# A change to a kernel

A Trainium2 kernel in Tile. Each change is traced through the code before it is run; then its result is given, and at the end why.

## The inputs

From the reference program:

~~~python
D_MODEL = 1024
BATCH = 1
SEQ = 512
DEPTH = 2
N_HEADS = 16
HEAD_DIM = D_MODEL // N_HEADS
D_FF = ((8 * D_MODEL // 3 + 127) // 128) * 128
CONV_WIDTH = 3
CHUNK = 64
Q_BLOCK = 128
N_A_LAYERS = DEPTH // 2
N_B_LAYERS = DEPTH - N_A_LAYERS
RMS_EPS = 1e-6
FORGET_BIAS = 3.0
kernel_name = "yoco_stickbreak_fox_convffn"
_drawn_inputs = setup_inputs
def setup_inputs(seed: int = 0) -> dict:
    key = jax.random.key(seed)
    ks = jax.random.split(key, 20)
    D, F, H = D_MODEL, D_FF, N_HEADS
    def w(k, shape, fan_in):
        return jax.random.normal(k, shape, jnp.float32) * fan_in ** -0.5
    def gain(k, shape):
        return 1.0 + 0.1 * jax.random.normal(k, shape, jnp.float32)
    return {
        "x": jax.random.normal(ks[0], (BATCH, SEQ, D), jnp.float32),
        "sb_pre_g": gain(ks[1], (N_A_LAYERS, D)),
        "sb_w_qkv": w(ks[2], (N_A_LAYERS, D, 3 * D), D),
        "sb_w_o": w(ks[3], (N_A_LAYERS, D, D), D),
        "sb_post_g": gain(ks[4], (N_A_LAYERS, D)),
        "kv_norm_g": gain(ks[5], (D,)),
        "w_kvf": w(ks[6], (D, 2 * D + H), D),
        "b_f": FORGET_BIAS + 0.5 * jax.random.normal(ks[7], (H,), jnp.float32),
        "fox_pre_g": gain(ks[8], (N_B_LAYERS, D)),
        "fox_w_q": w(ks[9], (N_B_LAYERS, D, D), D),
        "fox_w_o": w(ks[10], (N_B_LAYERS, D, D), D),
        "fox_post_g": gain(ks[11], (N_B_LAYERS, D)),
        "ffn_pre_g": gain(ks[12], (DEPTH, D)),
        "w_up": w(ks[13], (DEPTH, D, 2 * F), D),
        "conv_w": w(ks[14], (DEPTH, CONV_WIDTH, 2 * F), CONV_WIDTH),
        "conv_b": 0.02 * jax.random.normal(ks[15], (DEPTH, 2 * F), jnp.float32),
        "w_down": w(ks[16], (DEPTH, F, D), F),
        "ffn_post_g": gain(ks[17], (DEPTH, D)),
    }
def setup_inputs(seed=0):
    import zlib
    import numpy as np
    out = dict(_drawn_inputs(seed))
    spreads = {}
    factors = {}
    for name, (base, spread) in spreads.items():
        noise = np.random.default_rng([zlib.crc32(name.encode()), seed]).standard_normal(out[name].shape)
        drawn = base * np.exp(spread * noise) if base else spread * noise
        out[name] = __import__('jax').numpy.asarray(drawn.astype(out[name].dtype))
    for name, factor in factors.items():
        out[name] = (out[name] * factor).astype(out[name].dtype)
    return out
~~~

## The kernel

This version passes the check below.

~~~python
from contextlib import ExitStack
import concourse.bass as bass
import concourse.tile as tile
from concourse import mybir
from concourse.masks import make_identity
from concourse._compat import with_exitstack
F32 = mybir.dt.float32
F32R = mybir.dt.float32r
AF = mybir.ActivationFunctionType
ALU = mybir.AluOpType
AX = mybir.AxisListType
P = 128
T = 512
D = 1024
KT = D // P
NB = T // P
NH = 16
HD = 64
NPAIR = NH // 2
FF = 2816
NC = FF // P
EPS = 1e-6
NEG = -1.0e30
GUARD = 2.0**60
NW = 8
EARLY = 3
POOL_ROWS = (1, 5, 7)
FILL = (4, 5)
SCALE = HD**-0.5
ZOFF = {3: 0, 2: 512, 0: 896, 1: 1024}
ZLEN = 1280
def f32(ap):
    return ap.bitcast(F32)
@with_exitstack
def tile_trunk(
    ctx: ExitStack,
    tc: tile.TileContext,
    x: bass.AP,
    sb_pre_g: bass.AP,
    sb_w_qkv: bass.AP,
    sb_w_o: bass.AP,
    sb_post_g: bass.AP,
    kv_norm_g: bass.AP,
    w_kvf: bass.AP,
    b_f: bass.AP,
    fox_pre_g: bass.AP,
    fox_w_q: bass.AP,
    fox_w_o: bass.AP,
    fox_post_g: bass.AP,
    ffn_pre_g: bass.AP,
    w_up: bass.AP,
    conv_w: bass.AP,
    conv_b: bass.AP,
    w_down: bass.AP,
    ffn_post_g: bass.AP,
    out: bass.AP,
):
    nc = tc.nc
    const = ctx.enter_context(tc.tile_pool(name="const", bufs=1))
    wp = ctx.enter_context(tc.tile_pool(name="wp", bufs=1))
    small = ctx.enter_context(tc.tile_pool(name="small", bufs=4))
    psum = ctx.enter_context(tc.tile_pool(name="psum", bufs=1, space=bass.MemoryType.PSUM))
    PS = psum.tile([P, 8, T], F32, name="PS")
    PAIRS = (4, 0, 2, 6)
    turn = {"pj": 0, "zt": 0}
    def pair_of(i):
        b = PAIRS[i % 4]
        return PS[:, b : b + 2, :]
    def bank(kind):
        b = {"pj": 4, "zt": 6}[kind] + turn[kind] % 2
        turn[kind] += 1
        return PS[:, b, :]
    ident = const.tile([P, P], F32, name="ident")
    make_identity(nc, ident)
    mask_a = const.tile([P, P], mybir.dt.bfloat16, name="mask_a")
    mask_b = const.tile([P, P], F32, name="mask_b")
    for m, op, keep, drop in ((mask_a, ALU.is_gt, 1.0, 0.0), (mask_b, ALU.is_ge, 0.0, NEG)):
        nc.gpsimd.memset(m, keep)
        nc.gpsimd.affine_select(
            out=m, in_=m, compare_op=op, fill=drop, base=0, pattern=[[-1, P]], channel_multiplier=1
        )
    mhalf = const.tile([P, 1], F32, name="mhalf")
    nc.vector.memset(mhalf, -0.5)
    H = const.tile([P, NB, D], F32, name="H")
    AH = const.tile([P, KT, T], F32R, name="AH")
    AL = const.tile([P, KT, T], F32R, name="AL")
    xf = x.rearrange("o (b p) d -> p (o b) d", p=P)
    of = out.rearrange("o (b p) d -> p (o b) d", p=P)
    cw = const.tile([P, 2, 4 * 2 * NC], F32, name="cw")
    gcol = const.tile([P, 2 * KT], F32, name="gcol")
    negb = const.tile([P, 1], F32, name="negb")
    dsel = const.tile([P, NH], F32, name="dsel")
    kind = const.tile([P, 8], F32, name="kind")
    stream = []
    made = {}
    def col_tile(w, c0, n=P, k0=0, nk=KT, g=None):
        src = w.rearrange("(k p) c -> p k c", p=P)[:, k0 : k0 + nk, c0 : c0 + n]
        return (src, nk, n, None if g is None else g + k0, nc.vector)
    def row_tile(w, k, eng=nc.vector):
        return (w[k * P : (k + 1) * P, :].rearrange("(a p) c -> p a c", p=P), 1, D, None, eng)
    def make(i):
        src, nk, n, g, eng = stream[i]
        raw = wp.tile([P, nk, n], F32, name=f"raw{i}", tag="raw", bufs=2)
        hi = wp.tile([P, nk, n], F32R, name=f"whi{i}", tag="whi", bufs=NW)
        lo = wp.tile([P, nk, n], F32R, name=f"wlo{i}", tag="wlo", bufs=NW)
        nc.sync.dma_start(raw, src)
        if g is not None:
            for k in range(nk):
                s = gcol[:, g + k : g + k + 1]
                nc.scalar.activation(hi[:, k], raw[:, k], AF.Copy, scale=s)
                nc.vector.scalar_tensor_tensor(
                    out=lo[:, k], in0=raw[:, k], scalar=s, in1=f32(hi[:, k]), op0=ALU.mult, op1=ALU.subtract
                )
            made[i] = (hi, lo)
            return
        nc.scalar.copy(hi, raw)
        h = (nk * n) // 2
        fr, fh, fl = (t.rearrange("p k c -> p (k c)") for t in (raw, f32(hi), lo))
        for s in (slice(0, h), slice(h, 2 * h)):
            eng.tensor_tensor(out=fl[:, s], in0=fr[:, s], in1=fh[:, s], op=ALU.subtract)
        made[i] = (hi, lo)
    nmade = [0]
    nused = [0]
    def ahead(n):
        while nmade[0] < min(len(stream), n):
            make(nmade[0])
            nmade[0] += 1
    def take():
        i = nused[0]
        nused[0] += 1
        ahead(i + NW)
        return made.pop(i)
    wq, wk, wv = (sb_w_qkv[0, :, j * D : (j + 1) * D] for j in range(3))
    for g in range(4):
        for pr in range(2):
            c0 = (2 * g + pr) * P
            qk = [col_tile(wq, c0), col_tile(wk, c0)]
            v = [col_tile(wv, g * 256, 256, 4 * j, 4) for j in range(2)]
            stream += qk if pr else qk + v if g else v + qk
    stream += [row_tile(sb_w_o[0], k, nc.gpsimd if k in POOL_ROWS else nc.vector) for k in range(KT)]
    def ffn_stream(l):
        s = []
        for c in range(NC):
            s += [col_tile(w_up[l], c * P), col_tile(w_up[l], FF + c * P)]
        return s + [row_tile(w_down[l], k) for k in range(NC)]
    stream += ffn_stream(0)
    for g in range(4):
        for pr in range(2):
            c0 = (2 * g + pr) * P
            qk = [col_tile(fox_w_q[0], c0, g=KT), col_tile(w_kvf, c0, g=0)]
            v = [col_tile(w_kvf, D + g * 256, 256, 4 * j, 4, g=0) for j in range(2)]
            stream += qk if pr else qk + v if g else v + qk
    stream += [row_tile(fox_w_o[0], k, nc.gpsimd if k in POOL_ROWS else nc.vector) for k in range(KT)]
    stream += ffn_stream(1)
    users = []
    def ins(i):
        return getattr(i, "ins", i)
    def act_table(name):
        with ExitStack() as stack:
            for i in users[-8:]:
                stack.enter_context(tc.issue_after(i))
            ld = nc.scalar.preload_act_table_set(name)
        return tc.issue_after(ins(ld))
    def uses_table(i):
        users.append(ins(i))
    def w_stationary(ps, w, t0=0, t1=T, m=P):
        hi, lo = w
        n = 3 * KT
        i = 0
        for k in range(KT):
            for a, b in ((hi, AH), (hi, AL), (lo, AH)):
                nc.tensor.matmul(ps, a[:, k, :m], b[:, k, t0:t1], start=i == 0, stop=i == n - 1)
                i += 1
    def rstd_of(ss):
        nc.gpsimd.tensor_scalar(ss[:, 2:3], ss[:, 0:1], 1.0 / D, EPS, op0=ALU.mult, op1=ALU.add)
        nc.gpsimd.tensor_tensor(out=ss[:, 3:4], in0=ss[:, 2:3], in1=mhalf, op=ALU.pow)
        return ss[:, 3:4]
    def pre_block(b, g, t4, junk):
        ss = small.tile([P, 4], F32, name="ss")
        nc.scalar.activation(junk, H[:, b, :], AF.Square, accum_out=ss[:, 0:1])
        r = rstd_of(ss)
        if g is None:
            nc.scalar.activation(t4, H[:, b, :], AF.Copy, scale=r)
        else:
            nc.vector.scalar_tensor_tensor(out=t4, in0=H[:, b, :], scalar=r, in1=g, op0=ALU.mult, op1=ALU.mult)
        ps = pair_of(b).rearrange("p a (k c) -> p (a k) c", c=P)
        for k in range(KT):
            nc.tensor.transpose(ps[:, k, :], t4[:, k * P : (k + 1) * P], ident)
        sl = slice(b * P, (b + 1) * P)
        nc.scalar.copy(AH[:, :, sl], ps)
        nc.vector.tensor_tensor(out=AL[:, :, sl], in0=ps, in1=f32(AH[:, :, sl]), op=ALU.subtract)
    def post_block(b, y, g, t4, junk):
        ss = small.tile([P, 4], F32, name="ss")
        nc.scalar.activation(junk, y, AF.Square, accum_out=ss[:, 0:1])
        nc.vector.tensor_tensor(out=t4, in0=y, in1=g, op=ALU.mult)
        r = rstd_of(ss)
        nc.vector.scalar_tensor_tensor(
            out=H[:, b, :], in0=t4, scalar=r, in1=H[:, b, :], op0=ALU.mult, op1=ALU.add
        )
    def finish(b, y, g, t4, junk):
        ss = small.tile([P, 4], F32, name="ss")
        for c in range(2):
            s = slice(c * 512, (c + 1) * 512)
            nc.scalar.activation(junk[:, s], y[:, c, :], AF.Square, accum_out=ss[:, c : c + 1])
            nc.vector.tensor_tensor(out=t4[:, s], in0=y[:, c, :], in1=g[:, s], op=ALU.mult)
            nc.gpsimd.tensor_scalar(
                ss[:, 2:3], ss[:, c : c + 1], 1.0 / D, ss[:, 2:3] if c else EPS, op0=ALU.mult, op1=ALU.add
            )
        nc.gpsimd.tensor_tensor(out=ss[:, 3:4], in0=ss[:, 2:3], in1=mhalf, op=ALU.pow)
        for c in range(2):
            s = slice(c * 512, (c + 1) * 512)
            nc.vector.scalar_tensor_tensor(
                out=H[:, b, s], in0=t4[:, s], scalar=ss[:, 3:4], in1=H[:, b, s], op0=ALU.mult, op1=ALU.add
            )
            nc.sync.dma_start(of[:, b, s], H[:, b, s])
    def gain(pool, g):
        t = pool.tile([P, D], F32, name="g", tag="g", bufs=2)
        nc.sync.dma_start(t, g.rearrange("(o d) -> o d", o=1).broadcast_to([P, D]))
        return t
    class Attn:
        def __init__(self, pool, fox):
            self.pool, self.fox = pool, fox
            self.oT = pool.tile([P, NPAIR, T], F32, name="oT", bufs=1)
            self.qk = {}
            self.v = {}
            self.KL = [pool.tile([P, 2, T], F32R, name=f"KL{i}", bufs=1) for i in range(2)]
            if fox:
                self.QJ = [pool.tile([P, 2, T], F32R, name=f"QJ{i}", bufs=1) for i in range(2)]
            else:
                for t in self.KL:
                    nc.gpsimd.memset(f32(t[64:128, 0, :]), 0.0)
                    nc.gpsimd.memset(f32(t[0:64, 1, :]), 0.0)
                R = pool.tile([P, ZLEN], mybir.dt.bfloat16, name="R", bufs=1)
                nc.vector.memset(R, 1.0)
                for b in range(NB):
                    e = ZOFF[b] + (b + 1) * P
                    nc.vector.memset(R[:, e - 1 : e], 0.0)
                self.R = R
        def gates(self):
            pool = self.pool
            raw = pool.tile([P, KT, NH], F32, name="fraw", tag="ot", bufs=2)
            hi = pool.tile([P, KT, 8, NH], F32R, name="fhi", tag="QS", bufs=2)
            lo = pool.tile([P, KT, 8, NH], F32R, name="flo", tag="KH", bufs=2)
            nc.sync.dma_start(raw, w_kvf.rearrange("(k p) c -> p k c", p=P)[:, :, 2 * D :])
            for k in range(KT):
                s = gcol[:, k : k + 1]
                rk = raw[:, k : k + 1, :].broadcast_to([P, 8, NH])
                nc.scalar.activation(hi[:, k], rk, AF.Copy, scale=s)
                nc.vector.scalar_tensor_tensor(
                    out=lo[:, k], in0=rk, scalar=s, in1=f32(hi[:, k]), op0=ALU.mult, op1=ALU.subtract
                )
            ps = PS[:, PAIRS[0] + 1, :]
            ws = [t.rearrange("p k r h -> p k (r h)") for t in (hi, lo)]
            for t0 in (0, T // 2):
                w_stationary(ps[:, t0 : t0 + T // 2], ws, t0, t0 + T // 2)
            e = pool.tile([P, T], F32, name="ge", tag="ot", bufs=2)
            u = pool.tile([P, T], F32, name="gu", tag="ot", bufs=2)
            c = pool.tile([P, T], F32, name="gc", tag="PH", bufs=2)
            nc.scalar.activation(e, ps, AF.Exp, scale=-1.0, bias=negb)
            nc.vector.tensor_scalar(u, ps, -1.0, negb, op0=ALU.mult, op1=ALU.add)
            nc.scalar.activation(e, e, AF.Ln, bias=1.0)
            nc.vector.scalar_tensor_tensor(out=u, in0=e, scalar=17.0, in1=u, op0=ALU.min, op1=ALU.max)
            nc.vector.memset(e, 1.0)
            nc.vector.tensor_tensor_scan(c, e, u, 0.0, ALU.mult, ALU.add)
            ch = pool.tile([P, T], F32R, name="ch", tag="PL", bufs=2)
            cl = pool.tile([P, T], F32R, name="cl", tag="PL", bufs=2)
            nc.scalar.activation(ch, c, AF.Copy, scale=-1.0)
            nc.vector.scalar_tensor_tensor(out=cl, in0=c, scalar=-1.0, in1=f32(ch), op0=ALU.mult, op1=ALU.subtract)
            ST = pool.tile([P, T], F32R, name="ST", tag="PH", bufs=2)
            MV = pool.tile([P, T], F32R, name="MV", bufs=1)
            for t, j in ((ST, 0), (MV, 2)):
                nc.vector.tensor_scalar(
                    t, f32(ch), kind[:, 2 * j : 2 * j + 1], kind[:, 2 * j + 1 : 2 * j + 2], op0=ALU.mult, op1=ALU.add
                )
                nc.vector.scalar_tensor_tensor(
                    out=t, in0=f32(cl), scalar=kind[:, 2 * j + 2 : 2 * j + 3], in1=f32(t), op0=ALU.mult, op1=ALU.add
                )
            self.MV = MV
            for t in self.QJ:
                for o, h in ((slice(64, 128), 0), (slice(0, 64), 1)):
                    nc.scalar.copy(t[o, h, :], f32(ST[o]))
        def gate_keys(self, p):
            KL = self.qk[p][3]
            for o, h in ((slice(64, 128), 0), (slice(0, 64), 1)):
                s = dsel[o, 2 * p + h : 2 * p + h + 1]
                nc.gpsimd.tensor_scalar(KL[o, h, :], f32(self.MV[o]), s, 1.0, op0=ALU.mult, op1=ALU.mult)
        def project(self, p, halves=1, banks=None):
            pool = self.pool
            QS = pool.tile([P, 2, T], F32R, name="QS", bufs=2)
            KH = pool.tile([P, 2, T], F32R, name="KH", bufs=2)
            KL = self.KL[p % 2]
            w = take()
            ps = PS[:, banks[0], :] if banks else bank("pj")
            n = T // halves
            for j in range(halves):
                w_stationary(ps[:, j * n : (j + 1) * n], w, j * n, (j + 1) * n)
            A, B = slice(0, 64), slice(64, 128)
            for s, o, h in ((A, B, 0), (B, A, 1)):
                nc.scalar.mul(QS[s, h, :], ps[s], SCALE)
                if self.fox:
                    nc.scalar.mul(self.QJ[p % 2][s, h, :], ps[s], SCALE)
                nc.vector.scalar_tensor_tensor(
                    out=QS[o, h, :], in0=ps[s], scalar=SCALE, in1=f32(QS[s, h, :]),
                    op0=ALU.mult, op1=ALU.subtract,
                )
            w = take()
            ps = PS[:, banks[1], :] if banks else bank("pj")
            for j in range(halves):
                w_stationary(ps[:, j * n : (j + 1) * n], w, j * n, (j + 1) * n)
            for s, o, h in ((A, B, 0), (B, A, 1)):
                nc.scalar.copy(KH[s, h, :], ps[s])
                nc.scalar.copy(KH[o, h, :], ps[s])
                nc.vector.tensor_tensor(out=KL[s, h, :], in0=ps[s], in1=f32(KH[s, h, :]), op=ALU.subtract)
            self.qk[p] = (QS, KH, self.QJ[p % 2] if self.fox else QS, KL)
            if self.fox and p:
                self.gate_keys(p)
        def project_v(self, g, banks=None):
            V = [self.pool.tile([P, NB, 2, P], F32R, name="V", bufs=3) for _ in range(2)]
            w0, w1 = take(), take()
            per = 1 if banks else 2
            for b0 in range(0, NB, per):
                ps = PS[:, banks[b0], :256] if banks else bank("pj")
                for b in range(b0, b0 + per):
                    sl = slice(b * P, (b + 1) * P)
                    o = slice((b - b0) * 256, (b - b0 + 1) * 256)
                    i = 0
                    for k in range(KT):
                        hi, lo = (w0, w1)[k // 4]
                        for a, m in ((AH, hi), (AH, lo), (AL, hi)):
                            nc.tensor.matmul(ps[:, o], a[:, k, sl], m[:, k % 4, :], start=i == 0, stop=i == 3 * KT - 1)
                            i += 1
                pv = ps.rearrange("p (b j h d) -> p j b h d", b=per, j=2, d=HD)
                for j in range(2):
                    v = V[j][:, b0 : b0 + per]
                    nc.scalar.copy(v[:, :, :, 0:HD], pv[:, j])
                    nc.vector.tensor_tensor(
                        out=v[:, :, :, HD:], in0=pv[:, j], in1=f32(v[:, :, :, 0:HD]), op=ALU.subtract
                    )
            self.v[2 * g], self.v[2 * g + 1] = V
        def head(self, p, hh):
            pool, fox = self.pool, self.fox
            QS, KH, QJ, KL = self.qk[p]
            V = self.v[p]
            z = PS[:, 0:3, :].rearrange("p a c -> p (a c)")
            passes = [(QS[:, hh, :], KH[:, hh, :]), (QJ[:, hh, :], KL[:, hh, :])]
            for b in (3, 2, 0, 1):
                n = (b + 1) * P
                for i, (a, m) in enumerate(passes):
                    nc.tensor.matmul(
                        z[:, ZOFF[b] : ZOFF[b] + n], a[:, b * P : (b + 1) * P], m[:, :n],
                        start=i == 0, stop=i == len(passes) - 1,
                    )
            E = pool.tile([P, ZLEN], F32, name="ec", tag="ec", bufs=2 if fox else 4)
            zz = z[:, :ZLEN]
            def masked(t, mask, op):
                d = t[:, 384:ZLEN].rearrange("p (a c) -> p a c", c=128)[:, 0:7:3, :]
                m = mask.rearrange("p (o c) -> p o c", o=1).broadcast_to([P, 3, P])
                nc.vector.tensor_tensor(out=d, in0=d, in1=m, op=op)
                d = t[:, ZOFF[0] : ZOFF[0] + P]
                nc.vector.tensor_tensor(out=d, in0=d, in1=mask, op=op)
            if fox:
                masked(z, mask_b, ALU.add)
                st = small.tile([P, 12], F32, name="st")
                for b in (3, 2, 0, 1):
                    sl = slice(ZOFF[b], ZOFF[b] + (b + 1) * P)
                    nc.vector.reduce_max(st[:, b : b + 1], z[:, sl], axis=AX.X, negate=True)
                    i = nc.scalar.activation(
                        E[:, sl], z[:, sl], AF.Exp, bias=st[:, b : b + 1], accum_out=st[:, 4 + b : 5 + b]
                    )
                    uses_table(i)
                nc.vector.reciprocal(st[:, 8:12], st[:, 4:8])
                for b in (3, 2, 0, 1):
                    sl = slice(ZOFF[b], ZOFF[b] + (b + 1) * P)
                    (nc.vector if b == NB - 1 else nc.gpsimd).tensor_scalar(
                        E[:, sl], E[:, sl], st[:, 8 + b : 9 + b], 1.0, op0=ALU.mult, op1=ALU.mult
                    )
            else:
                C = pool.tile([P, ZLEN], F32, name="ec", tag="ec", bufs=4)
                nc.scalar.activation(E, zz, AF.Exp)
                nc.vector.tensor_scalar(E, E, GUARD, None, op0=ALU.min)
                masked(E, mask_a, ALU.mult)
                nc.scalar.activation(C, E, AF.Ln, bias=1.0)
                nc.vector.tensor_tensor_scan(C[:, ::-1], self.R[:, ::-1], C[:, ::-1], 0.0, ALU.mult, ALU.add)
                uses_table(nc.scalar.activation(C, C, AF.Exp, scale=-1.0))
                nc.vector.tensor_tensor(out=E, in0=E, in1=C, op=ALU.mult)
            av = PS[:, 3, :]
            i = 0
            for js in ((0,), (1, 3), (2,)):
                zt = bank("zt")
                o = 0
                for j in js:
                    for b in range(j, NB):
                        tr = nc.tensor.transpose(
                            zt[:, o : o + P], E[:, ZOFF[b] + j * P : ZOFF[b] + (j + 1) * P], ident
                        )
                        o += P
                PH = pool.tile([P, T], F32R, name="PH", bufs=2)
                PL = pool.tile([P, T], F32R, name="PL", bufs=2)
                nc.scalar.copy(PH[:, :o], zt[:, :o])
                nc.vector.tensor_tensor(out=PL[:, :o], in0=zt[:, :o], in1=f32(PH[:, :o]), op=ALU.subtract)
                o = 0
                for j in js:
                    n = (NB - j) * P
                    for m in (PH, PL):
                        mm = nc.tensor.matmul(
                            av[:, j * P :], V[:, j, hh, :], m[:, o : o + n],
                            start=i == 0, stop=i == 7,
                        )
                        i += 1
                    o += n
            s = slice(64 * hh, 64 * hh + 64)
            o = slice(64 - 64 * hh, 128 - 64 * hh)
            ot = pool.tile([P, T], F32, name="ot", tag="ot", bufs=2 if self.fox else 1)
            nc.scalar.copy(ot[s], av[o])
            nc.vector.tensor_tensor(out=self.oT[s, p, :], in0=av[s], in1=ot[s], op=ALU.add)
            return ins(tr), ins(mm)
        def run(self):
            self.project_v(0, PAIRS)
            if self.fox:
                self.gates()
                self.project(0, 2, (PAIRS[1] + 1, PAIRS[2] + 1))
                self.gate_keys(0)
            else:
                self.project(0, 2, (PAIRS[0] + 1, PAIRS[1] + 1))
            for p in range(NPAIR):
                self.head(p, 0)
                if p + 1 < NPAIR:
                    self.project(p + 1)
                end = self.head(p, 1)
                if p % 2 and p + 1 < NPAIR:
                    self.project_v((p + 1) // 2)
            for p in range(NPAIR):
                nc.scalar.copy(AH[:, p, :], self.oT[:, p, :])
                (nc.gpsimd if p < 4 else nc.vector).tensor_tensor(
                    out=AL[:, p, :], in0=self.oT[:, p, :], in1=f32(AH[:, p, :]), op=ALU.subtract
                )
            return end
    def unit(b, k, n, a, w, cols=(0, 1)):
        y = pair_of(b)
        sl = slice(b * P, (b + 1) * P)
        ah, al = a
        hi, lo = w
        for i, (s, m) in enumerate(((ah, hi), (ah, lo), (al, hi))):
            for c in cols:
                mm = nc.tensor.matmul(
                    y[:, c, :], s[:, sl], m[:, 0, c * 512 : (c + 1) * 512],
                    start=k == 0 and i == 0, stop=k == n - 1 and i == 2,
                )
        return ins(mm)
    def flat_pair(i):
        return pair_of(i).rearrange("p a c -> p (a c)")
    def out_proj(done, heads_end):
        w = {}
        after = []
        one = [(1, k) for k in range(KT)]
        order = [(0, k) for k in range(KT - 2)] + one[: FILL[0]] + [(0, KT - 2), heads_end[0]]
        order += one[FILL[0] : FILL[1]] + [heads_end[1]] + one[FILL[1] :]
        order += [(0, KT - 1)] + [(b, k) for b in (2, 3) for k in range(KT)]
        for step in order:
            if not isinstance(step, tuple):
                after.append(step)
                continue
            b, k = step
            if k not in w:
                w[k] = take()
            with ExitStack() as stack:
                for i in after:
                    stack.enter_context(tc.issue_after(i))
                after = [unit(b, k, KT, (AH[:, k, :], AL[:, k, :]), w[k])]
            if k == KT - 1:
                done(b)
    def down_proj(lhs, done, final, last=4):
        held = []
        for k in range(NC):
            w = take()
            a = lhs(k)
            if k >= NC - last:
                held.append((k, a, w))
                continue
            for b in (0, 2, 3, 1):
                end = unit(b, k, NC, a, w)
        for b in range(NB):
            for cols in ((0,), (1,)) if final and b == NB - 1 else ((0, 1),):
                with tc.issue_after(end):
                    for k, a, w in held:
                        end2 = unit(b, k, NC, a, w, cols)
                end = end2
            done(b)
    def ffn_phase(l, heads_end, post_g, next_g, final):
        with tc.tile_pool(name=f"ffn{l}", bufs=2) as pool:
            g1 = gain(pool, post_g)
            g2 = gain(pool, ffn_pre_g[l])
            junk = pool.tile([P, D], mybir.dt.bfloat16, name="junk", bufs=1)
            def mixed(b):
                t4 = pool.tile([P, D], F32, name="t4", tag="t4", bufs=3)
                post_block(b, flat_pair(b), g1, t4, junk)
                pre_block(b, g2, t4, junk)
            out_proj(mixed, heads_end)
            act = pool.tile([P, NC, T], F32, name="act", bufs=1)
            def up(c, w, t0, t1):
                for i in range(2):
                    w_stationary(pair_of(c)[:, i, t0:t1], w[i], t0, t1)
            def gate(c):
                y = pair_of(c)
                hc2 = pool.tile([P, 2, T], F32, name="hc", tag="t4", bufs=3)
                hs = []
                for i in range(2):
                    col = cw[:, l, :].rearrange("p (w c) -> p w c", w=4)[:, :, i * NC + c]
                    hc = hc2[:, i, :]
                    nc.scalar.activation(hc, y[:, i, :], AF.Identity, scale=col[:, 2:3], bias=col[:, 3:4])
                    for s in (1, 2):
                        nc.vector.scalar_tensor_tensor(
                            out=hc[:, s:], in0=y[:, i, : T - s], scalar=col[:, 2 - s : 3 - s], in1=hc[:, s:],
                            op0=ALU.mult, op1=ALU.add,
                        )
                    hs.append(hc)
                uses_table(nc.scalar.activation(hs[0], hs[0], AF.Gelu_apprx_tanh))
                nc.vector.tensor_tensor(out=act[:, c, :], in0=hs[0], in1=hs[1], op=ALU.mult)
            with act_table("gelu_apprx_tanh_and_others"):
                ws = [(take(), take()) for _ in range(EARLY)]
                for t0 in (0, T // 2):
                    for c in range(EARLY):
                        up(c, ws[c], t0, t0 + T // 2)
                for c in range(EARLY):
                    gate(c)
                for c in range(EARLY, NC):
                    up(c, (take(), take()), 0, T)
                    gate(c)
            def lhs(k):
                ah = pool.tile([P, T], F32R, name="ah", bufs=4)
                al = pool.tile([P, T], F32R, name="al", bufs=4)
                nc.scalar.copy(ah, act[:, k, :])
                nc.vector.tensor_tensor(out=al, in0=act[:, k, :], in1=f32(ah), op=ALU.subtract)
                return ah, al
            g3 = gain(pool, ffn_post_g[l])
            def fed(b):
                t4 = pool.tile([P, D], F32, name="t4", tag="t4", bufs=3)
                if final and b == NB - 1:
                    finish(b, pair_of(b), g3, t4, junk)
                    return
                post_block(b, flat_pair(b), g3, t4, junk)
                if final:
                    nc.sync.dma_start(of[:, b, :], H[:, b, :])
                else:
                    pre_block(b, next_g, t4, junk)
            down_proj(lhs, fed, final)
    with tc.tile_pool(name="pre", bufs=2) as pool:
        junk = pool.tile([P, D], mybir.dt.bfloat16, name="junk", bufs=1)
        nc.sync.dma_start(H[:, 0, :], xf[:, 0, :])
        g1 = gain(pool, sb_pre_g[0])
        nc.sync.dma_start(H[:, 1, :], xf[:, 1, :])
        ahead(2)
        nc.sync.dma_start(H[:, 2, :], xf[:, 2, :])
        nc.sync.dma_start(H[:, 3, :], xf[:, 3, :])
        ahead(4)
        for b in range(NB):
            t4 = pool.tile([P, D], F32, name="t4", tag="t4", bufs=3)
            pre_block(b, g1, t4, junk)
        nb = 2 * NC
        for l in range(2):
            rows = [conv_w[l, w].rearrange("(c p) -> c p", p=P) for w in range(3)]
            rows.append(conv_b[l].rearrange("(c p) -> c p", p=P))
            for i in range(2):
                t = pool.tile([2 * nb, P], F32, name="crow")
                nc.sync.dma_start(t[0:nb], rows[2 * i])
                nc.sync.dma_start(t[nb : 2 * nb], rows[2 * i + 1])
                ps = bank("zt")[:, : 2 * nb]
                nc.tensor.transpose(ps, t, ident[: 2 * nb, : 2 * nb])
                nc.vector.tensor_copy(cw[:, l, 2 * i * nb : 2 * (i + 1) * nb], ps)
        t = pool.tile([2 * KT, P], F32, name="grow")
        nc.sync.dma_start(t[0:KT], kv_norm_g.rearrange("(k p) -> k p", p=P))
        nc.sync.dma_start(t[KT:], fox_pre_g[0].rearrange("(k p) -> k p", p=P))
        ps = bank("zt")[:, : 2 * KT]
        nc.tensor.transpose(ps, t, ident[: 2 * KT, : 2 * KT])
        nc.vector.tensor_copy(gcol, ps)
        t = pool.tile([P, NH], F32, name="bf")
        nc.sync.dma_start(t, b_f.rearrange("(o h) -> o h", o=1).broadcast_to([P, NH]))
        nc.vector.reduce_sum(dsel, ident.rearrange("p (g h) -> p h g", h=NH), axis=AX.X)
        nc.vector.tensor_tensor(out=t, in0=t, in1=dsel, op=ALU.mult)
        nc.vector.reduce_sum(negb, t, axis=AX.X, negate=True)
        r = small.tile([P, 4], F32, name="rows")
        nc.vector.reduce_sum(r, ident.rearrange("p (h j c) -> p j h c", h=2, j=4), axis=AX.XY)
        nc.vector.tensor_copy(kind[:, 0:1], r[:, 0:1])
        nc.vector.tensor_tensor(out=kind[:, 1:2], in0=r[:, 2:3], in1=r[:, 3:4], op=ALU.add)
        nc.vector.tensor_copy(kind[:, 2:3], r[:, 1:2])
        nc.vector.tensor_scalar(kind[:, 4:5], r[:, 2:3], -1.0, None, op0=ALU.mult)
        nc.vector.tensor_tensor(out=kind[:, 5:6], in0=r[:, 0:1], in1=r[:, 1:2], op=ALU.add)
        nc.vector.tensor_scalar(kind[:, 6:7], r[:, 3:4], -1.0, None, op0=ALU.mult)
    with tc.tile_pool(name="attn0", bufs=2) as pool:
        with act_table("natural_log_exp_and_others"):
            end = Attn(pool, False).run()
    ffn_phase(0, end, sb_post_g[0], None, False)
    with tc.tile_pool(name="attn1", bufs=2) as pool:
        with act_table("natural_log_exp_and_others"):
            end = Attn(pool, True).run()
    ffn_phase(1, end, fox_post_g[0], None, True)
_INS = [
    "x", "sb_pre_g", "sb_w_qkv", "sb_w_o", "sb_post_g", "kv_norm_g", "w_kvf", "b_f", "fox_pre_g", "fox_w_q",
    "fox_w_o", "fox_post_g", "ffn_pre_g", "w_up", "conv_w", "conv_b", "w_down", "ffn_post_g",
]
_OUTS = [((1, T, D), "float32")]
def kernel(**inputs):
    import numpy as np
    import concourse.bacc as bacc
    from concourse.bass_utils import run_bass_kernel_spmd
    nc = bacc.Bacc("TRN2", target_bir_lowering=False, num_devices=1)
    arrays, args = {}, []
    for name in _INS:
        a = np.ascontiguousarray(np.asarray(inputs[name]))
        arrays[name + "_dram"] = a
        args.append(nc.dram_tensor(name + "_dram", a.shape, mybir.dt.from_np(a.dtype), kind="ExternalInput").ap())
    for i, (shape, dt) in enumerate(_OUTS):
        args.append(nc.dram_tensor(f"out_{i}_dram", shape, getattr(mybir.dt, dt), kind="ExternalOutput").ap())
    with tile.TileContext(nc, schedule_with_timeline_sim=True) as tc:
        tile_trunk(tc, *args)
    nc.finalize()
    return run_bass_kernel_spmd(nc, [arrays], core_ids=[0]).results[0]["out_0_dram"]
~~~

## The check

Each version is built for the chip and then run in the instruction-level simulator with its race detector on. The run must end, and the outputs must be finite and agree with the reference within bounds. A version can fail by a data race, a semaphore race, a deadlock, NaN or inf, wrong values, a read of memory that it has not written, or a refusal by the build. The simulator fills memory that was never written with NaN and refuses most reads of bytes that still belong to an earlier tile. Tile gives a tile its slot at its first write; tiles of one tag take their slots in the order in which the code first writes them, while other ready work may be reordered; a deadlock over slots is found when the kernel is built. The race detector takes semaphore waits and drains, with what follows from them, as order. Queue order serves between TensorE's matmuls and transposes, except in the row-tile case below; on another engine it does not order a compute instruction's write after an earlier compute instruction's read, whatever the distance. It also counts as data races, when nothing orders them, two engines on one PSUM bank and 32-partition quadrant, reads included; two matmuls from different row tiles of one tiling mode into one bank and quadrant; and two Pool instructions in which different Q7 cores both read or both write the same 16 partitions, the cores being counted from each operand's start partition. A wait on an engine's compute instruction covers its earlier compute instructions. Most reads of SBUF or PSUM bytes last written under another tensor's name are refused, padding included.

## Change 1, to the kernel above

~~~diff
--- before.py
+++ after.py
@@ -23,8 +23,8 @@
 NEG = -1.0e30
 GUARD = 2.0**60
 NW = 8
+NRAW = 2
 EARLY = 3
-POOL_ROWS = (1, 5, 7)
 FILL = (4, 5)
 SCALE = HD**-0.5
 ZOFF = {3: 0, 2: 512, 0: 896, 1: 1024}
@@ -95,12 +95,12 @@
     made = {}
     def col_tile(w, c0, n=P, k0=0, nk=KT, g=None):
         src = w.rearrange("(k p) c -> p k c", p=P)[:, k0 : k0 + nk, c0 : c0 + n]
-        return (src, nk, n, None if g is None else g + k0, nc.vector)
-    def row_tile(w, k, eng=nc.vector):
-        return (w[k * P : (k + 1) * P, :].rearrange("(a p) c -> p a c", p=P), 1, D, None, eng)
+        return (src, nk, n, None if g is None else g + k0)
+    def row_tile(w, k):
+        return (w[k * P : (k + 1) * P, :].rearrange("(a p) c -> p a c", p=P), 1, D, None)
     def make(i):
-        src, nk, n, g, eng = stream[i]
-        raw = wp.tile([P, nk, n], F32, name=f"raw{i}", tag="raw", bufs=2)
+        src, nk, n, g = stream[i]
+        raw = wp.tile([P, nk, n], F32, name=f"raw{i}", tag="raw", bufs=NRAW)
         hi = wp.tile([P, nk, n], F32R, name=f"whi{i}", tag="whi", bufs=NW)
         lo = wp.tile([P, nk, n], F32R, name=f"wlo{i}", tag="wlo", bufs=NW)
         nc.sync.dma_start(raw, src)
@@ -114,10 +114,8 @@
             made[i] = (hi, lo)
             return
         nc.scalar.copy(hi, raw)
-        h = (nk * n) // 2
-        fr, fh, fl = (t.rearrange("p k c -> p (k c)") for t in (raw, f32(hi), lo))
-        for s in (slice(0, h), slice(h, 2 * h)):
-            eng.tensor_tensor(out=fl[:, s], in0=fr[:, s], in1=fh[:, s], op=ALU.subtract)
+        nc.scalar.activation(lo, raw, AF.Copy, scale=-1.0)
+        nc.gpsimd.dma_start(lo, src, accum_op=ALU.add)
         made[i] = (hi, lo)
     nmade = [0]
     nused = [0]
@@ -137,7 +135,7 @@
             qk = [col_tile(wq, c0), col_tile(wk, c0)]
             v = [col_tile(wv, g * 256, 256, 4 * j, 4) for j in range(2)]
             stream += qk if pr else qk + v if g else v + qk
-    stream += [row_tile(sb_w_o[0], k, nc.gpsimd if k in POOL_ROWS else nc.vector) for k in range(KT)]
+    stream += [row_tile(sb_w_o[0], k) for k in range(KT)]
     def ffn_stream(l):
         s = []
         for c in range(NC):
@@ -150,7 +148,7 @@
             qk = [col_tile(fox_w_q[0], c0, g=KT), col_tile(w_kvf, c0, g=0)]
             v = [col_tile(w_kvf, D + g * 256, 256, 4 * j, 4, g=0) for j in range(2)]
             stream += qk if pr else qk + v if g else v + qk
-    stream += [row_tile(fox_w_o[0], k, nc.gpsimd if k in POOL_ROWS else nc.vector) for k in range(KT)]
+    stream += [row_tile(fox_w_o[0], k) for k in range(KT)]
     stream += ffn_stream(1)
     users = []
     def ins(i):
~~~

### Trace

**Step 1. Hunks.**
- Constants: `NRAW = 2` is added and `POOL_ROWS` is removed.
- `col_tile` and `row_tile` return 4-tuples without an engine. `make` unpacks four, and tag `raw` takes `bufs=NRAW`, still 2.
- Non-gain branch of `make`: two half `tensor_tensor` subtractions are replaced by `nc.scalar.activation(lo, raw, AF.Copy, scale=-1.0)` and `nc.gpsimd.dma_start(lo, src, accum_op=ALU.add)`. This touches tags `raw` and `wlo`, the ScalarE and Pool queues, and DRAM weights. No PSUM bank is touched.
- The two `stream +=` lines for the output-projection rows drop the engine argument.

**Step 2. Names and tuples.** `POOL_ROWS` occurred in its definition and in the two `row_tile` list comprehensions, and all three are changed. `row_tile(w_down[l], k)` in `ffn_stream` already passed two arguments. `src, nk, n, g = stream[i]` matches `(src, nk, n, None if ...)` and `(..., 1, D, None)`. `NRAW` is a module constant defined before use. `h, fr, fh, fl` have no other use. Python raises nothing here.

**Step 3. Space.** `raw` was 2 slots of 4 KiB per partition and is still that; `whi` and `wlo` stay at 8 slots each. No tile is added.

**Step 4. What lands in `lo`.** Is the value still raw − hi? `nc.scalar.copy(hi, raw)` gives hi = r(raw) with float32r rounding. The activation gives r(−raw). Any rounding that treats signs alike makes this exactly −hi. ScalarE computes in fp32 and `scale=-1.0` only flips a sign, so the rounding on write is the only loss. The DMA then adds `src`, the very DRAM bytes that `raw` was loaded from. The result is src − hi, rounded to float32r at the destination, just as the old subtraction was rounded on its write to `lo`. The algebra agrees, sign included: it is +src with −hi, not the reverse.

**Step 5. Is the DMA legal on its engine?** The Trainium skill's DMA page ties both per-element accumulate and a dtype cast to descriptors generated by GpSimd, and says that a float32r destination always casts. `lo` is F32R and `src` is F32, so the transfer casts and accumulates, and it is issued from `nc.gpsimd`. Both requirements are met. Whether the source could be rounded to float32r before the add is a separate question. If so, r(src) − hi would be 0 and the low part would vanish, leaving single-pass weight precision. The Trainium skill does not say in which order the cast and the add occur, nor does any printed line. That remains a residual risk of wrong values, or of a builder refusal, without evidence for either.

**Step 6. Shapes and descriptors.** At i=0, `col_tile(wq, 0)`: `src` is [128, 8, 128] and `lo` is [128, 8, 128]. A `v` tile is [128, 4, 256] on both sides. A row tile is [128, 1, 1024] on both sides. The last dimension is contiguous in every case (512 B, 1 KiB, 4 KiB). Dim 0 of `lo` is the partition, and later dims step within the row. The first kind has 1024 runs, about 64 per engine over 16 engines, far from any count limit shown. Each destination element is named once, so one DMA does not accumulate twice onto a word.

**Step 7. Order between the activation and the accumulate.** The accumulating DMA reads the destination and writes it later; an earlier write must have landed. The writer is ScalarE on `lo`, and the DMA names the same tile as its output. Tile records this at least as write after write, across different processors, so it emits a semaphore wait before the DMA is issued. Even if the builder regarded the destination as only written, the wait is the same. The read half therefore sees −hi, not the NaN fill or the earlier tile.

**Step 8. Order to the reader.** `w_stationary` reads `lo[:, k, :m]`, and `project_v` and `unit` read it as the moving operand. The last writer is the DMA, so the matmul waits on the full completion count under Tile's generated semaphores. Nothing else accesses `lo` between the two, so no other accumulate can lose an update. The second read of `src` meets only reads: DRAM weights are inputs that no instruction writes.

**Step 9. Slot reuse, by hand.** Tile i=8 takes the `wlo` slot of i=0. First write: the activation on ScalarE. The release of tile 0 depends on all of its accessors: the activation, the DMA and the matmuls. So activation 8 waits for the matmuls of `take()` 0, which themselves waited for DMA 0. A middle trip, such as the first gain tile after `ffn_stream(0)`, writes `lo` by VectorE into a slot whose previous DMA is covered the same way. The last row tile has no successor. `raw` of i is freed after two ScalarE reads, where formerly ScalarE and VectorE or Pool read it, so the i+2 load waits for those.

**Step 10. Deadlock.** Can the Pool queue block behind a DMA that waits for something behind it? DMA i waits on activation i, which waits on raw's load and on the matmuls of tile i−8. Those matmuls may need `AH`/`AL` from `pre_block`, whose `rstd_of` runs on Pool. A cycle through it needs DMA i queued before that `rstd_of`. At the start `ahead(2)` and `ahead(4)` make tiles 0 to 3, with all 8 slots free, so these DMAs wait on no matmul. Later, activation i gets its slot only once the release of tile i−8 has been scheduled, and the `rstd_of` feeding those matmuls is scheduled before them. DMA i follows, so the Pool order runs forwards. `first_write` order of `hi`, then `lo`, is code order on each tag.

**Step 11. Table blocks and neighbours.** Inside `act_table(...)`, the new activation gets the same NoSync edge to the load that `nc.scalar.copy(hi, raw)` gets. The Trainium skill's ScalarE page says copy is filler in every set, so no table is missed. Removing the Pool subtractions leaves Pool with fewer compute pairs, and descriptor generation writes no tile by itself. The DMA touches no PSUM.

**Step 12. Weighing.** Names, shapes, slots and waits close. The riskiest access is the accumulate into `lo`: its order is closed by the shared tile in `activation(lo, ...)` and `dma_start(lo, ...)`, its legality by the issue from `nc.gpsimd`. What stays open is how cast and add combine for float32r; if it goes badly, the fault would be wrong values or a refusal. The forecast is a pass.

Verdict before the run: it passes the check (chance of passing: 69 in 100).

### Result

The version passed the check. It also gave the right result on a Trainium2 chip.

## Why change 1 passed

A near version was refused by the build:

~~~text
ValueError: Not enough space for pool "attn0" with 84.5 kb per partition, max_allocated=0 in MemoryType.SB. There was 76.5 kb per partition left
  Pool allocated at kernel.py:587
  line 613, in kernel: tile_trunk(tc, *args)
~~~

From that version to this one:

~~~diff
--- before.py
+++ after.py
@@ -24,5 +24,5 @@
 GUARD = 2.0**60
 NW = 8
-NRAW = 4
+NRAW = 2
 EARLY = 3
 FILL = (4, 5)
@@ -116,5 +116,5 @@
         nc.scalar.copy(hi, raw)
         nc.scalar.activation(lo, raw, AF.Copy, scale=-1.0)
-        nc.gpsimd.dma_start(lo, raw, accum_op=ALU.add)
+        nc.gpsimd.dma_start(lo, src, accum_op=ALU.add)
         made[i] = (hi, lo)
     nmade = [0]
~~~

The place that could most easily have broken is SBUF space, and `NRAW = 2` keeps it right. It feeds `tag="raw", bufs=NRAW`, the two slots the passing kernel wrote as `bufs=2`. Every `raw` shape takes 4 KiB per partition: 8×128, 4×256 and 1×1024 floats of 4 bytes.

The near version had `NRAW = 4`, so 8 KiB more. The build then found 76.5 kb left where pool "attn0" needs 84.5 kb, a gap of exactly 8 kb. With two slots, 84.5 kb is left by that arithmetic, so "attn0" just fits. The rule, that a pool must fit in the space left per partition, comes from the message; the slot sizes come from the code.

The new `lo` path holds by the code and the skill pages. `activation(lo, raw, AF.Copy, scale=-1.0)` and `dma_start(lo, src, accum_op=ALU.add)` name one tile, so Tile orders the accumulate after the −hi write and before the matmuls that read `lo`. The Trainium skill's DMA page ties accumulate and cast to GpSimd, the engine that issues it. Both the check and the chip gave right values.

The trace in hindsight. The forecast was right. Step 3 decided the space question: two `raw` slots of 4 KiB, none added; it did not form the total, which the message shows has nothing to spare.

Step 6 is false in "At i=0, `col_tile(wq, 0)`". For g=0, pr=0 the stream is `v + qk`, so i=0 is the `wv` tile, [128, 4, 256]; `col_tile(wq, 0)` is i=2. The other shapes and the 64 runs per engine for [128, 8, 128] recount correctly.

Step 5 left open whether the source is rounded to float32r before the add, which would lose the low part, or the build refuses. The pass settles the refusal; on the low part it shows only that the values stay within the check's bounds, which are not printed.

To carry over. When a change makes a pool's slot count a constant, multiply the change in slots by the largest tile of that tag and compare it with what later pools leave. For an accumulating, casting DMA, check that GpSimd issues it and that the tile it adds into is written first under the same name.
